# A change to a kernel

A Trainium2 kernel in raw Bass for eight cores. Each change is traced through the code before it is run; then its result is given, and at the end why.

## The inputs

From the reference program:

~~~python
D_MODEL = 2048
BATCH = 4
SEQ = 2048
DEPTH = 2
DEC_BATCH = 32
DEC_SEQ = 1
PAST_LEN = 16384
PAGE_SIZE = 128
N_HEADS = 16
KV_HEADS = 4
HEAD_DIM = 64
GROUP = N_HEADS // KV_HEADS
ATTN_W = N_HEADS * HEAD_DIM
KV_W = KV_HEADS * HEAD_DIM
WINDOW = 128
ATTN_SCALE = HEAD_DIM ** -0.5
NEG_INF = -1e30
N_BUCKETS = 32
MAX_DISTANCE = 128
CONV_W = D_MODEL // 4
CONV_K = 3
POOL_W = D_MODEL // 4
POOL_WINDOWS = (2, 4, 8, 16)
N_POOL_GROUPS = 4
POOL_GROUP = POOL_W // N_POOL_GROUPS
POOL_PREV = 15
IN_W = ATTN_W + 2 * KV_W + 3 * CONV_W + POOL_W
D_FF = 5632
DEEPNORM_ALPHA = (2 * DEPTH) ** 0.25
DEEPNORM_BETA = (8 * DEPTH) ** -0.25
LN_EPS = 1e-5
kernel_name = "hymba_swa_conv_pool_deepnorm_step"
def setup_inputs(seed: int = 0) -> dict:
    key = jax.random.key(seed)
    ks = jax.random.split(key, 24)
    nrm = lambda kk, shape, s=1.0: jax.random.normal(kk, shape, jnp.float32) * s
    wc = min(WINDOW, PAST_LEN)
    return {
        'x_prompt': nrm(ks[0], (BATCH, SEQ, D_MODEL)),
        'x_sample': nrm(ks[1], (DEC_BATCH, DEC_SEQ, D_MODEL)),
        'cache_k': nrm(ks[2], (DEPTH, DEC_BATCH, wc, KV_HEADS, HEAD_DIM)),
        'cache_v': nrm(ks[3], (DEPTH, DEC_BATCH, wc, KV_HEADS, HEAD_DIM)),
        'state_conv': nrm(ks[4], (DEPTH, DEC_BATCH, CONV_K - 1, CONV_W)),
        'state_pool': nrm(ks[5], (DEPTH, DEC_BATCH, POOL_PREV, POOL_W)),
        'state_ffn': nrm(ks[6], (DEPTH, DEC_BATCH, CONV_K - 1, 2 * D_FF)),
        'rel_table': nrm(ks[7], (N_BUCKETS, N_HEADS), 0.5),
        'w_in': nrm(ks[8], (DEPTH, D_MODEL, IN_W), D_MODEL ** -0.5),
        'conv_w': nrm(ks[9], (DEPTH, CONV_K, CONV_W), CONV_K ** -0.5),
        'pool_w': nrm(ks[10], (DEPTH, N_POOL_GROUPS, POOL_GROUP, POOL_GROUP), POOL_GROUP ** -0.5),
        'pool_scale': 1.0 + nrm(ks[11], (DEPTH, POOL_W), 0.1),
        'sinks': nrm(ks[12], (DEPTH, N_HEADS), 0.5),
        'w_o': nrm(ks[13], (DEPTH, D_MODEL, D_MODEL), D_MODEL ** -0.5 * DEEPNORM_BETA),
        'ln1_g': 1.0 + nrm(ks[14], (DEPTH, D_MODEL), 0.02),
        'ln1_b': nrm(ks[15], (DEPTH, D_MODEL), 0.02),
        'w_up': nrm(ks[16], (DEPTH, D_MODEL, 2 * D_FF), D_MODEL ** -0.5),
        'ffn_conv_w': nrm(ks[17], (DEPTH, CONV_K, 2 * D_FF), CONV_K ** -0.5),
        'w_down': nrm(ks[18], (DEPTH, D_FF, D_MODEL), D_FF ** -0.5 * DEEPNORM_BETA),
        'ln2_g': 1.0 + nrm(ks[19], (DEPTH, D_MODEL), 0.02),
        'ln2_b': nrm(ks[20], (DEPTH, D_MODEL), 0.02),
    }
~~~

## The kernel

This version passes the check below. Parts that the changes do not touch are left out, as marked.

~~~python
import contextlib
import math
import numpy as np
import concourse.bass as bass
import concourse.mybir as mybir
from concourse.bass_utils import run_bass_kernel_spmd
F32 = mybir.dt.float32
BF16 = mybir.dt.bfloat16
ALU = mybir.AluOpType
AF = mybir.ActivationFunctionType
AX = mybir.AxisListType
D = 2048
NCH = 16
SEQ = 2048
H = 260
NM = 1024
NP = H + NM
NS = 4
NT = NP + NS
INW = 3584
DFF = 5632
NFT = 88
NHEAD = 16
WIN = 128
ALPHA = 4.0 ** 0.25
SCALE = 64 ** -0.5
EPS = 1e-5
NEG = -1e30
# ... lines 29 to 34 stand in the diff
        self.eng = eng
        self.fn = fn
        self.deps = set()
        self.dma = dma
# ... lines 39 to 47 left out
class Prog:
# ... lines 49 to 58 left out
    def add(self, eng, fn, reads=(), writes=(), dma=False):
# ... lines 60 to 99 left out
    def pe(self, fn, reads=(), writes=()):
        return self.add("pe", fn, reads, writes)
    def act(self, fn, reads=(), writes=()):
        return self.add("act", fn, reads, writes)
    def dve(self, fn, reads=(), writes=()):
        return self.add("dve", fn, reads, writes)
    def dma(self, eng, fn, reads=(), writes=()):
        return self.add(eng, fn, reads, writes, dma=True)
# ... lines 108 to 183 left out
def groups(lo, hi, mx=512):
    n = hi - lo
    k = (n + mx - 1) // mx
    out = []
    base, rem = divmod(n, k)
    a = lo
    for i in range(k):
        b = a + base + (1 if i < rem else 0)
        out.append((a, b))
        a = b
    return out
class SB:
    def __init__(self, name, tile, col0=0):
        self.name, self.t, self.c0 = name, tile, col0
    def ap(self, c, lo, hi, p0=0, p1=128):
        return self.t[p0:p1, c, lo - self.c0:hi - self.c0]
    def res(self, c, lo, hi):
        return [(self.name, c, b) for b in range(lo // 128, (hi - 1) // 128 + 1)]
class _Stop(Exception):
    pass
def build(stop=None, dbg=False):
# ... lines 205 to 207 left out
            raise _Stop()
    nc = bass.Bass("TRN2", target_bir_lowering=False)
    def din(name, shape, dt=F32):
# ... lines 211 to 232 stand in the diff
    ident_d = din("ident", [128, 128])
# ... lines 234 to 251 stand in the diff
        dbg_R2a = dout("dbg_R2a", [128, 8 * (NT - 128)])
        dbg_R2b = dout("dbg_R2b", [128, 3 * NT])
    st = contextlib.ExitStack()
    with st:
        def sb(name, shape, dt=F32):
            return st.enter_context(nc.sbuf_tensor(name, list(shape), dt))
        xT_t = sb("xT", [128, NCH, NT - 128])
        X_t = sb("X", [128, NCH, NT], BF16)
        R2a_t = sb("R2a", [128, 8, NT - 128], BF16)
        R2b_t = sb("R2b", [128, 3, NT], BF16)
        Vt = sb("Vt", [128, 11, 4, 66], BF16)
        NSLAB = 5
        slabs = [sb(f"slab{i}", [128, 16, 128], BF16) for i in range(NSLAB)]
# ... lines 265 to 268 left out
        ident_f = sb("ident_f", [128, 128])
# ... lines 270 to 274 left out
        lnp_s = sb("lnp_s", [128, NCH, 8])
        cw_s = sb("cw_s", [128, 4, 6])
        fcw_s = sb("fcw_s", [128, NFT, 6])
        psc_s = sb("psc_s", [128, 4, 2])
        pw_s = sb("pw_s", [128, 8, 128], BF16)
# ... lines 280 to 283 left out
        stc = sb("stc", [128, 2, 4, 8])
        stp = sb("stp", [128, 2, 4, 60])
        stf = sb("stf", [128, NFT, 8])
        fst = sb("fst", [128, 2 * JB, 6])
        kcT = sb("kcT", [128, NS, 2, 128], BF16)
        veff = sb("veff", [128, NS, 4, 64], BF16)
        cst = sb("cst", [128, 4, 10])
        pst = sb("pst", [128, 4, 75])
# ... lines 292 to 294 left out
        P = Prog(nc)
        xT = SB("xT", xT_t, 128)
        X = SB("X", X_t, 0)
        class R2cls:
            def ap(self, c, lo, hi, p0=0, p1=128):
                if c < 8:
                    return R2a_t[p0:p1, c, lo - 128:hi - 128]
                return R2b_t[p0:p1, c - 8, lo:hi]
            def res(self, c, lo, hi):
                return [("R2", c, b) for b in range(lo // 128, (hi - 1) // 128 + 1)]
        R2 = R2cls()
        state = {"ps": 0, "scr": 0, "slab": 0}
        def ps_next():
            i = state["ps"] % 8
            state["ps"] += 1
            return PSB[i], ("ps", i)
        def scr_next():
            i = state["scr"] % NSCR
            state["scr"] += 1
            return scr[i], ("scr", i)
        def slab_next():
# ... lines 316 to 328 stand in the diff
                rap, rres = rhs(k, lo, hi)
                P.pe(lambda e, k=k, rap=rap: e.matmul(ps[m0:m1, 0:hi - lo], lhsT=sl[:, k, m0:m1], rhs=rap,
                                                       start=(k == 0), stop=(k == nk - 1)),
                     reads=[sres] + rres, writes=[psres])
        def rhsX(k, lo, hi):
# ... lines 334 to 362 stand in the diff
            simple_load(ident_f[:, :], ident_d, "ident_f")
            simple_load(gmask[:, :], gmask_d, "gmask")
            simple_load(keymask[:, :], keymask_d, "keymask")
# ... lines 366 to 372 stand in the diff
            P.dve(lambda e: e.memset(ones_b[:, :], 1.0), writes=["ones_b"])
            P.dve(lambda e: e.memset(ones_f[:, :], 1.0), writes=["ones_f"])
            P.dve(lambda e: e.memset(eps_t[:, :], EPS), writes=["eps"])
# ... lines 376 to 419 stand in the diff
            RIN = (0 if l == 0 else 128, NT)
            RMX = (128 if l == 0 else 256, NT)
# ... lines 422 to 459 stand in the diff
                prev = None
                for (lo, hi) in groups(*RPRE):
                    psg, rg = ps_next()
                    mm_group(psg, rg, slg[0], slg[1], 16, rhsX, lo, hi)
                    psc, rc = ps_next()
                    mm_group(psc, rc, slc[0], slc[1], 16, rhsX, lo, hi)
                    psh, rh = ps_next()
                    mm_group(psh, rh, slh[0], slh[1], 16, rhsX, lo, hi)
                    n = hi - lo
                    gbt, gbr = scr_next()
                    gct, gcr = scr_next()
                    ut, ur = scr_next()
# ... lines 472 to 505 left out
                    if hi == NT:
# ... lines 507 to 510 left out
                        P.dve(lambda e, cs=cs, st0=st0: e.tensor_scalar(out=cs, in0=st0, scalar1=w0, scalar2=None, op0=ALU.mult),
                              reads=["stc", "cw"], writes=["small"])
                        P.dve(lambda e, cs=cs, st1=st1: e.scalar_tensor_tensor(
                            out=cs, in0=st1, scalar=w1, in1=cs, op0=ALU.mult, op1=ALU.add), reads=["stc", "cw", "small"], writes=["small"])
                        P.dve(lambda e, cs=cs, ut=ut, so=so: e.scalar_tensor_tensor(
                            out=cs, in0=ut[:, 2 + so:2 + so + 4], scalar=w2, in1=cs, op0=ALU.mult, op1=ALU.add),
                            reads=[ur, "cw", "small"], writes=["small"])
                        P.dve(lambda e, cs=cs, gbt=gbt, so=so, j=j: e.tensor_tensor(
                            out=R2.ap(j, NP, NT), in0=gbt[:, so:so + 4], in1=cs, op=ALU.mult),
                            reads=[gbr, "small"], writes=R2.res(j, NP, NT))
                        P.dve(lambda e, ut=ut, so=so, j=j: e.tensor_copy(out=cst[:, j, 0:2], in_=ut[:, so:so + 2]),
                              reads=[ur], writes=[("cst", j)])
                        cv_ = cst[:, j, 2:10].rearrange("p (s r) -> p r s", r=2)
# ... lines 524 to 537 stand in the diff
            def pool_body(g, gi):
                wsz = 2 << g
                tp = tps[g]
                psp, rp, lo, hi = tp[gi]
                n = hi - lo
                a0, a0r = scr_next()
                P.act(lambda e, a0=a0, psp=psp, n=n: e.activation(out=a0[:, 16:16 + n], in_=psp[:, 0:n], func=AF.Copy),
# ... lines 545 to 596 left out
                if hi == NT:
# ... lines 598 to 602 left out
                    P.dve(lambda e, pv=pv, sv=sv: e.tensor_copy(out=pv[:, :, 0:14], in_=sv[:, :, 1:15]), reads=["stp"], writes=[("pst", g)])
# ... lines 604 to 609 left out
                    else:
                        P.dve(lambda e, ws_=ws_, sv=sv, wsz=wsz: e.tensor_reduce(out=ws_, in_=sv[:, :, 16 - wsz:15], axis=AX.X, op=ALU.add),
                              reads=["stp"], writes=["small"])
# ... lines 613 to 618 left out
                    ps2, ps2r = ps_next()
                    P.pe(lambda e, ps2=ps2, dsb=dsb, g=g: e.matmul(ps2[:, 0:4], lhsT=pw_s[:, l * 4 + g, :], rhs=dsb[:, 0:4], start=True, stop=True),
                         reads=["small", "pw"], writes=[ps2r])
                    P.act(lambda e, ps2=ps2, g=g: e.activation(
# ... lines 623 to 630 stand in the diff
                        for gen in list(gens):
                            try:
# ... lines 633 to 649 stand in the diff
                    P.dve(lambda e, ps=ps, lo=lo, hi=hi, m=m: e.scalar_tensor_tensor(
                        out=xT.ap(m, lo, hi), in0=xT.ap(m, lo, hi), scalar=ALPHA, in1=ps[:, 0:hi - lo], op0=ALU.mult, op1=ALU.add),
                        reads=[psres] + xT.res(m, lo, hi), writes=xT.res(m, lo, hi))
            stage(f'L{l}_wo1')
            qhead = {}
            for t in range(8):
                gA = 2 * (t // 4)
                hA = 4 * gA + t % 4
# ... lines 658 to 669 stand in the diff
                    P.act(lambda e, ps=ps, lo=lo, hi=hi, c=c: e.activation(out=R2.ap(8 + c, lo, hi), in_=ps[:, 0:hi - lo], func=AF.Copy),
                          reads=[psres], writes=R2.res(8 + c, lo, hi))
                ps, psres = ps_next()
                for k in range(16):
                    P.pe(lambda e, ps=ps, k=k, sl=sl: e.matmul(ps[:, 0:128], lhsT=X.ap(k, NP - 128, NP), rhs=sl[:, k, :], start=(k == 0), stop=(k == 15)),
                         reads=[sres] + X.res(k, NP - 128, NP), writes=[psres])
                ot, otr = scr_next()
                P.act(lambda e, ps=ps, ot=ot: e.activation(out=ot[:, 0:128], in_=ps[:, 0:128], func=AF.Copy), reads=[psres], writes=[otr])
                P.dma("sp", lambda e, ot=ot, c=c: e.dma_start(out=kp[l, :, c * 128:(c + 1) * 128], in_=ot[:, 0:128]), reads=[otr], writes=[("o_kp", l, c)])
                ps, psres = ps_next()
                for k in range(16):
                    P.pe(lambda e, ps=ps, k=k, sl=sl: e.matmul(ps[0:NS, 0:128], lhsT=X.ap(k, NP, NT), rhs=sl[:, k, :], start=(k == 0), stop=(k == 15)),
                         reads=[sres] + X.res(k, NP, NT), writes=[psres])
                ot, otr = scr_next()
                P.act(lambda e, ps=ps, ot=ot: e.activation(out=ot[0:NS, 0:128], in_=ps[0:NS, 0:128], func=AF.Copy), reads=[psres], writes=[otr])
                P.dma("sp", lambda e, ot=ot, c=c: e.dma_start(out=ks[l, :, 127, c * 128:(c + 1) * 128], in_=ot[0:NS, 0:128]), reads=[otr],
                      writes=[("o_ks", l, 9, 1 + c)])
            for s in range(NS):
                P.dve(lambda e, s=s: e.tensor_copy(out=kcT[:, s, :, 0], in_=R2b_t[:, 0:2, NP + s]),
# ... lines 689 to 695 stand in the diff
                    for i, (lo, hi) in enumerate(blk):
                        for k in range(16):
                            P.pe(lambda e, ps=ps, k=k, sl=sl, lo=lo, hi=hi, i=i: e.matmul(
                                ps[0:hi - lo, i * 128:(i + 1) * 128], lhsT=X.ap(k, lo, hi), rhs=sl[:, k, :], start=(k == 0), stop=(k == 15)),
                                reads=[sres] + X.res(k, lo, hi), writes=[psres])
# ... lines 701 to 720 left out
                ot, otr = scr_next()
# ... lines 722 to 727 left out
                ot, otr = scr_next()
# ... lines 729 to 743 left out
            for kvh in range(4):
# ... lines 745 to 814 left out
                def stageC2(atb, dnr, q0, nq):
                    pst_, pstr = ps_next()
                    pstb = pst_[:, :].bitcast(BF16)
                    for i in range(2):
                        P.pe(lambda e, i=i: e.transpose(out=pstb[:, i * 128:i * 128 + nq], in_=atb[0:nq, i * 128:(i + 1) * 128],
                                                        identity=ident_b[0:nq, 0:nq]), reads=[dnr, "ident_b"], writes=[pstr])
# ... lines 821 to 856 left out
                for j in range(4):
# ... lines 858 to 861 left out
                    for s in range(NS):
# ... lines 863 to 866 left out
                    dn, dnr = scr_next()
# ... lines 868 to 870 left out
                    P.dve(lambda e, dn=dn: e.reciprocal(out=dn[ob:ob + 64, 4:8], in_=dn[ob:ob + 64, 0:4]), reads=[dnr], writes=[dnr])
                    P.dve(lambda e, dn=dn, pso=pso: e.tensor_tensor(out=X.ap(h // 2, NP, NT, ob, ob + 64), in0=pso[ob:ob + 64, 0:4],
                                                                    in1=dn[ob:ob + 64, 4:8], op=ALU.mult),
# ... lines 874 to 880 stand in the diff
                    P.dve(lambda e, ps=ps, lo=lo, hi=hi, m=m: e.tensor_tensor(
                        out=xT.ap(m, lo, hi), in0=xT.ap(m, lo, hi), in1=ps[:, 0:hi - lo], op=ALU.add),
                        reads=[psres] + xT.res(m, lo, hi), writes=xT.res(m, lo, hi))
            stage(f'L{l}_wo2')
            def layer_norm(gi_, bi_):
                G = groups(*RMX)
                info = {}
                def stats(gi):
                    lo, hi = G[gi]
                    n = hi - lo
                    ps1, ps1r = ps_next()
                    ps2, ps2r = ps_next()
# ... lines 893 to 911 left out
                def norm(gi):
# ... lines 913 to 941 left out
                    while pend:
# ... lines 943 to 945 left out
                    if gi + 1 < len(G):
                        stats(gi + 1)
                    norm(gi)
# ... lines 949 to 963 stand in the diff
                        n2 = hi - glo
                        phi = min(hi, NP)
                        m = phi - lo
                        cv_pair = []
                        for hv in range(2):
                            tix, sl, sres = hv_info[hv]
                            fw0 = fcw_s[:, tix, l * 3 + 0:l * 3 + 1]
                            fw1 = fcw_s[:, tix, l * 3 + 1:l * 3 + 2]
                            fw2 = fcw_s[:, tix, l * 3 + 2:l * 3 + 3]
                            ps, psres = ps_next()
                            mm_group(ps, psres, sl, sres, 16, rhsX, glo, hi)
                            if glo <= H - 4 and H <= hi:
# ... lines 976 to 987 left out
                            if hi == NT:
                                so2 = NP - glo
                                fi = jj + hv * JB
# ... lines 991 to 1001 left out
                fres = [("fst", i) for i in range(2 * JB)]
                for hv in range(2):
                    t0_ = b * JB + hv * (NFT // 2)
                    svv = stf[:, t0_:t0_ + JB, :].rearrange("p t (s r) -> p t r s", r=2)
                    wv = [fcw_s[:, t0_:t0_ + JB, l * 3 + kk:l * 3 + kk + 1].to_broadcast([128, JB, 4]) for kk in range(3)]
                    us = fst[:, hv * JB:(hv + 1) * JB, 2:6]
                    P.dve(lambda e, hv=hv, svv=svv, wv=wv: e.tensor_tensor(out=cs[:, hv], in0=svv[:, :, 0, :], in1=wv[0], op=ALU.mult),
                          reads=["stf", "fcw"], writes=[str_])
                    P.dve(lambda e, hv=hv, svv=svv, wv=wv: e.tensor_tensor(out=t2[:, hv], in0=svv[:, :, 1, :], in1=wv[1], op=ALU.mult),
                          reads=["stf", "fcw"], writes=[str_])
                    P.dve(lambda e, hv=hv: e.tensor_tensor(out=cs[:, hv], in0=cs[:, hv], in1=t2[:, hv], op=ALU.add), reads=[str_], writes=[str_])
                    P.dve(lambda e, hv=hv, us=us, wv=wv: e.tensor_tensor(out=t2[:, hv], in0=us, in1=wv[2], op=ALU.mult),
                          reads=fres + ["fcw"], writes=[str_])
                    P.dve(lambda e, hv=hv: e.tensor_tensor(out=cs[:, hv], in0=cs[:, hv], in1=t2[:, hv], op=ALU.add), reads=[str_], writes=[str_])
                P.act(lambda e: e.activation(out=cs[:, 0], in_=cs[:, 0], func=AF.Silu), reads=[str_], writes=[str_])
                P.dve(lambda e: e.tensor_tensor(out=R2a_t[:, 0:8, NP - 128:NT - 128], in0=cs[:, 0, 0:8, :], in1=cs[:, 1, 0:8, :], op=ALU.mult),
# ... lines 1018 to 1043 stand in the diff
                        if b == 0:
                            P.dve(lambda e, ps=ps, lo=lo, hi=hi, m=m: e.scalar_tensor_tensor(
                                out=xT.ap(m, lo, hi), in0=xT.ap(m, lo, hi), scalar=ALPHA, in1=ps[:, 0:hi - lo], op0=ALU.mult, op1=ALU.add),
                                reads=[psres] + xT.res(m, lo, hi), writes=xT.res(m, lo, hi))
                        else:
                            P.dve(lambda e, ps=ps, lo=lo, hi=hi, m=m: e.tensor_tensor(
                                out=xT.ap(m, lo, hi), in0=xT.ap(m, lo, hi), in1=ps[:, 0:hi - lo], op=ALU.add),
                                reads=[psres] + xT.res(m, lo, hi), writes=xT.res(m, lo, hi))
# ... lines 1052 to 1054 left out
        try:
            if stop == '__done__':
                raise _Stop()
# ... lines 1058 to 1080 stand in the diff
            allres = list(P.lastw.keys())
            P.dma("sp", lambda e: e.dma_start(out=dbg_xT.rearrange("p (c n) -> p c n", c=NCH), in_=xT_t[:, :, :]), reads=allres, writes=["dbg1"])
            P.dma("pool", lambda e: e.dma_start(out=dbg_X.rearrange("p (c n) -> p c n", c=NCH), in_=X_t[:, :, :]), reads=allres, writes=["dbg2"])
            P.dma("pool", lambda e: e.dma_start(out=dbg_R2a.rearrange("p (c n) -> p c n", c=8), in_=R2a_t[:, :, :]), reads=allres, writes=["dbg3"])
            P.dma("pool", lambda e: e.dma_start(out=dbg_R2b.rearrange("p (c n) -> p c n", c=3), in_=R2b_t[:, :, :]), reads=allres, writes=["dbg4"])
# ... lines 1086 to 1097 left out
def make_in_maps(x_prompt, x_sample, cache_k, cache_v, state_conv, state_pool, state_ffn,
                 rel_table, w_in, conv_w, pool_w, pool_scale, sinks, w_o, ln1_g, ln1_b,
                 w_up, ffn_conv_w, w_down, ln2_g, ln2_b):
    f = lambda a: np.ascontiguousarray(np.asarray(a), dtype=np.float32)
    x_prompt, x_sample = f(x_prompt), f(x_sample)
    cache_k, cache_v = f(cache_k), f(cache_v)
    state_conv, state_pool, state_ffn = f(state_conv), f(state_pool), f(state_ffn)
# ... lines 1105 to 1107 left out
    dist = np.concatenate([qq + 128 - kk, qq - kk], axis=1)
    valid = (dist >= 0) & (dist < WIN)
    bucket = _t5_bucket_np(np.arange(WIN))
    bidx = bucket[np.clip(dist, 0, WIN - 1)]
# ... lines 1112 to 1123 stand in the diff
    for c in range(8):
        b, half = c // 2, c % 2
        if half == 0:
            xh = np.concatenate([np.zeros((H, D), np.float32), x_prompt[b, 0:NM]], 0)
        else:
            xh = x_prompt[b, NM - H:SEQ]
# ... lines 1130 to 1132 left out
        if half == 0:
            cols = np.arange(11 * 128).reshape(11, 128).T
            keymask[cols < H] = NEG
            smask[:] = 0.0
            pos = np.arange(16)
            for g in range(4):
                w = 2 << g
# ... lines 1140 to 1152 stand in the diff
    return in_maps
def assemble(R):
    y_prompt = np.zeros((4, SEQ, D), np.float32)
    y_sample = np.zeros((32, 1, D), np.float32)
    k_prompt = np.zeros((2, 4, 128, 4, 64), np.float32)
    v_prompt = np.zeros((2, 4, 128, 4, 64), np.float32)
    conv_prompt = np.zeros((2, 4, 2, 512), np.float32)
    pool_prompt = np.zeros((2, 4, 15, 512), np.float32)
    ffn_prompt = np.zeros((2, 4, 2, 2 * DFF), np.float32)
    k_sample = np.zeros((2, 32, 128, 4, 64), np.float32)
    v_sample = np.zeros((2, 32, 128, 4, 64), np.float32)
    conv_sample = np.zeros((2, 32, 2, 512), np.float32)
    pool_sample = np.zeros((2, 32, 15, 512), np.float32)
    ffn_sample = np.zeros((2, 32, 2, 2 * DFF), np.float32)
# ... lines 1167 to 1186 stand in the diff
    if "nc" not in _CACHE:
        _CACHE["nc"] = build()
    nc = _CACHE["nc"]
    in_maps = make_in_maps(**inputs)
    res = run_bass_kernel_spmd(nc, in_maps, core_ids=list(range(8)))
    return assemble(res.results)
~~~

## The check

Each version is built for the chip and then run in the instruction-level simulator with its race detector on. The run must end, and the outputs must be finite and agree with the reference within bounds. A version can fail by a data race, a semaphore race, a deadlock, NaN or inf, wrong values, a read of memory that it has not written, or a refusal by the build. The simulator fills memory that was never written with NaN and refuses most reads of bytes that still belong to an earlier tile.

## Change 1, to the kernel above

~~~diff
--- before.py
+++ after.py
@@ -29,6 +29,7 @@
 OQ, OK_, OV, OGB, OGC, OH_, OPIN = 0, 1024, 1280, 1536, 2048, 2560, 3072
 JB = 11
 NBATCH = 4
+ATTNW = 1024
 class _Ins:
     __slots__ = ("eng", "fn", "deps", "dma", "sig", "val", "semi", "pos", "fsz")
     def __init__(self, eng, fn, dma):
@@ -211,22 +212,22 @@
         return nc.dram_tensor(name, list(shape), dt, kind="ExternalInput").ap()
     def dout(name, shape):
         return nc.dram_tensor(name, list(shape), F32, kind="ExternalOutput").ap()
-    xh = din("xh", [NP, D])
-    xs = din("xs", [NS, D])
+    xh = din("xh", [128, NCH, NT])
+    ckT = din("ckT", [2, 128, NS, 2, 128])
     ck = din("ck", [2, NS, 128, 256])
     cv = din("cv", [2, NS, 128, 256])
-    s_conv = din("s_conv", [2, NS * 2, 512])
-    s_pool = din("s_pool", [2, NS * 15, 512])
-    s_ffn = din("s_ffn", [2, NS * 2, 2 * DFF])
-    w_in = din("w_in", [2, D, INW])
-    w_o = din("w_o", [2, D, D])
-    w_up = din("w_up", [2, D, 2 * DFF])
-    w_down = din("w_down", [2, DFF, D])
-    conv_w = din("conv_w", [6, 512])
-    ffn_cw = din("ffn_cw", [6, 2 * DFF])
-    pool_w = din("pool_w", [2, 4, 128, 128])
-    pool_scale = din("pool_scale", [2, 512])
-    lnp = din("lnp", [8, D])
+    s_conv = din("s_conv", [128, 2, 4, 8])
+    s_pool = din("s_pool", [128, 2, 4, 60])
+    s_ffn = din("s_ffn", [2, 128, NFT, 8])
+    w_in = din("w_in", [2, 28, 128, NCH * 128])
+    w_o = din("w_o", [2, 2, NCH, 128, 8 * 128])
+    w_up = din("w_up", [2, NFT, 128, NCH * 128])
+    w_down = din("w_down", [2, NBATCH, NCH, 128, JB * 128])
+    conv_w = din("conv_w", [128, 4, 6])
+    ffn_cw = din("ffn_cw", [128, NFT, 6])
+    pool_w = din("pool_w", [128, 8, 128])
+    pool_scale = din("pool_scale", [128, 4, 2])
+    lnp = din("lnp", [128, NCH, 8])
     sinks = din("sinks", [128, 32])
     tbl = din("tbl", [NHEAD, 128, 256])
     gmask_d = din("gmask", [128, 256])
@@ -234,18 +235,15 @@
     keymask_d = din("keymask", [128, 11])
     smask_d = din("smask", [128, 16])
     prat_d = din("prat", [128, 64])
-    yp = dout("yp", [NM, D])
-    ys = dout("ys", [NS, D])
+    yT = dout("yT", [128, NCH, NM + NS])
     kp = dout("kp", [2, 128, 256])
     vp = dout("vp", [2, 128, 256])
-    convp = dout("convp", [2, 2, 512])
-    poolp = dout("poolp", [2, 15, 512])
-    ffnp = dout("ffnp", [2, 2, 2 * DFF])
     ks = dout("ks", [2, NS, 128, 256])
     vs = dout("vs", [2, NS, 128, 256])
-    convs = dout("convs", [2, NS * 2, 512])
-    pools = dout("pools", [2, NS * 15, 512])
-    ffns = dout("ffns", [2, NS * 2, 2 * DFF])
+    convT = dout("convT", [2, 128, 4, 10])
+    poolT = dout("poolT", [2, 128, 4, 75])
+    ffnT = dout("ffnT", [2, NBATCH, 128, 2 * JB, 6])
+    ffno = dout("ffno", [2, 128, NFT, NS])
     if dbg:
         dbg_xT = dout("dbg_xT", [128, NCH * (NT - 128)])
         dbg_X = dout("dbg_X", [128, NCH * NT])
@@ -316,13 +314,10 @@
             i = state["slab"] % NSLAB
             state["slab"] += 1
             return slabs[i], ("slab", i)
-        def load_slab(pieces, nk):
+        def load_slab(src, nk):
             sl, sres = slab_next()
-            for src, c0 in pieces:
-                ncols = src.shape[1]
-                P.dma("pool", lambda e, sl=sl, src=src, c0=c0, ncols=ncols: e.dma_start(
-                    out=sl[:, 0:nk, c0:c0 + ncols], in_=src.rearrange("(k p) c -> p k c", p=128)),
-                    writes=[sres])
+            P.dma("pool", lambda e: e.dma_start(out=sl[:, 0:nk, :], in_=src.rearrange("p (k c) -> p k c", k=nk)),
+                  writes=[sres])
             return sl, sres
         def mm_group(ps, psres, sl, sres, nk, rhs, lo, hi, m0=0, m1=128):
             for k in range(nk):
@@ -334,29 +329,6 @@
             return X.ap(k, lo, hi), X.res(k, lo, hi)
         def rhsR2(k, lo, hi):
             return R2.ap(k, lo, hi), R2.res(k, lo, hi)
-        def load_T(src, R, C, dst_fn, dres, q="sp"):
-            per = max(1, min(512 // R, 4))
-            pc = 0
-            while pc < C:
-                w = min(512, C - pc)
-                stg, sres = scr_next()
-                P.dma(q, lambda e, stg=stg, pc=pc, w=w: e.dma_start(out=stg[0:R, 0:w], in_=src[:, pc:pc + w]),
-                      writes=[sres])
-                nchunk = w // 128
-                c = 0
-                while c < nchunk:
-                    n = min(per, nchunk - c)
-                    ps, psres = ps_next()
-                    for i in range(n):
-                        P.pe(lambda e, ps=ps, stg=stg, c=c, i=i: e.transpose(
-                            out=ps[:, i * R:(i + 1) * R], in_=stg[0:R, (c + i) * 128:(c + i + 1) * 128],
-                            identity=ident_f[0:R, 0:R]), reads=[sres, "ident_f"], writes=[psres])
-                    dst = dst_fn(pc // 128 + c, n)
-                    P.act(lambda e, ps=ps, dst=dst, n=n: e.activation(
-                        out=dst, in_=ps[:, 0:n * R].rearrange("p (n r) -> p n r", r=R), func=AF.Copy),
-                        reads=[psres], writes=[dres])
-                    c += n
-                pc += w
         try:
             def simple_load(tile_ap, src, res, q="sp"):
                 P.dma(q, lambda e: e.dma_start(out=tile_ap, in_=src), writes=[res])
@@ -366,7 +338,7 @@
             simple_load(smask[:, :], smask_d, "smask")
             simple_load(prat[:, :], prat_d, "prat")
             simple_load(es_s[:, :], sinks, "es")
-            P.dma("pool", lambda e: e.dma_start(out=pw_s[:, :, :], in_=pool_w.rearrange("l g k m -> k (l g) m")),
+            P.dma("pool", lambda e: e.dma_start(out=pw_s[:, :, :], in_=pool_w),
                   writes=["pw"])
             P.act(lambda e: e.activation(out=es_s[:, :], in_=es_s[:, :], func=AF.Exp), reads=["es"], writes=["es"])
             P.dve(lambda e: e.tensor_copy(out=ident_b[:, :], in_=ident_f[:, :]), reads=["ident_f"], writes=["ident_b"])
@@ -376,44 +348,20 @@
             P.dve(lambda e: e.memset(Vt[:, :, :, 64:66], 1.0), writes=["Vt_ones"])
             P.dve(lambda e: e.memset(Vt[:, :, :, 0:64], 0.0), writes=[("Vt", b) for b in range(11)])
             stage('s0')
-            load_T(lnp, 8, D, lambda c, n: lnp_s[:, c:c + n, :], "lnp")
-            load_T(conv_w, 6, 512, lambda c, n: cw_s[:, c:c + n, :], "cw")
-            load_T(ffn_cw, 6, 2 * DFF, lambda c, n: fcw_s[:, c:c + n, :], "fcw")
-            load_T(pool_scale, 2, 512, lambda c, n: psc_s[:, c:c + n, :], "psc")
-            for l in range(2):
-                load_T(s_conv[l], 8, 512, lambda c, n, l=l: stc[:, l, c:c + n, :], "stc")
-                load_T(s_pool[l], 60, 512, lambda c, n, l=l: stp[:, l, c:c + n, :], "stp")
+            simple_load(lnp_s[:, :, :], lnp, "lnp", "act")
+            simple_load(cw_s[:, :, :], conv_w, "cw", "act")
+            simple_load(fcw_s[:, :, :], ffn_cw, "fcw", "act")
+            simple_load(psc_s[:, :, :], pool_scale, "psc", "act")
+            simple_load(stc[:, :, :, :], s_conv, "stc", "act")
+            simple_load(stp[:, :, :, :], s_pool, "stp", "act")
             stage('s1')
-            def load_x_block(src, ntok, col0):
-                for hf in range(4):
-                    stg, sres = scr_next()
-                    P.dma("sp" if hf % 2 == 0 else "pool", lambda e, stg=stg, hf=hf: e.dma_start(out=stg[0:ntok, :], in_=src[:, hf * 512:(hf + 1) * 512]),
-                          writes=[sres])
-                    ps, psres = ps_next()
-                    for i in range(4):
-                        P.pe(lambda e, ps=ps, stg=stg, i=i: e.transpose(
-                            out=ps[:, i * 128:i * 128 + ntok], in_=stg[0:ntok, i * 128:(i + 1) * 128],
-                            identity=ident_f[0:ntok, 0:ntok]), reads=[sres, "ident_f"], writes=[psres])
-                    c0 = hf * 4
-                    src_ps = ps[:, :].rearrange("p (n r) -> p n r", r=128)[:, :, 0:ntok]
-                    wrX = []
-                    for c in range(c0, c0 + 4):
-                        wrX += X.res(c, col0, col0 + ntok)
-                    if col0 >= 128:
-                        wrT = []
-                        for c in range(c0, c0 + 4):
-                            wrT += xT.res(c, col0, col0 + ntok)
-                        P.act(lambda e, src_ps=src_ps, c0=c0: e.activation(
-                            out=xT_t[:, c0:c0 + 4, col0 - 128:col0 - 128 + ntok], in_=src_ps, func=AF.Copy), reads=[psres], writes=wrT)
-                        P.dve(lambda e, c0=c0: e.tensor_copy(
-                            out=X_t[:, c0:c0 + 4, col0:col0 + ntok], in_=xT_t[:, c0:c0 + 4, col0 - 128:col0 - 128 + ntok]), reads=wrT, writes=wrX)
-                    else:
-                        P.act(lambda e, src_ps=src_ps, c0=c0: e.activation(
-                            out=X_t[:, c0:c0 + 4, col0:col0 + ntok], in_=src_ps, func=AF.Copy), reads=[psres], writes=wrX)
-            for b in range(10):
-                load_x_block(xh[b * 128:(b + 1) * 128, :], 128, b * 128)
-            load_x_block(xh[1280:1284, :], 4, 1280)
-            load_x_block(xs[:, :], NS, NP)
+            for lo, hi in ((0, 512), (512, 896), (896, NT)):
+                wr = [r for c in range(NCH) for r in X.res(c, lo, hi)]
+                P.dma("pool", lambda e, lo=lo, hi=hi: e.dma_start(out=X_t[:, :, lo:hi], in_=xh[:, :, lo:hi]), writes=wr)
+            for lo, hi in ((128, 512), (512, 896), (896, NT)):
+                wr = [r for c in range(NCH) for r in xT.res(c, lo, hi)]
+                P.dma("sp", lambda e, lo=lo, hi=hi: e.dma_start(out=xT_t[:, :, lo - 128:hi - 128], in_=xh[:, :, lo:hi]),
+                      writes=wr)
         except _Stop:
             stop = '__done__'
         def layer(l):
@@ -422,38 +370,27 @@
             RPRE = (RMX[0] - 16, NT)
             def lnvec(c, which):
                 return lnp_s[:, c, l * 4 + which:l * 4 + which + 1]
-            load_T(s_ffn[l], 8, 2 * DFF, lambda c, n: stf[:, c:c + n, :], "stf")
+            P.dma("sp", lambda e: e.dma_start(out=stf[:, :, :], in_=s_ffn[l]), writes=["stf"])
+            P.dma("pool", lambda e: e.dma_start(out=kcT[:, :, :, :], in_=ckT[l]), writes=[("kcT", s_) for s_ in range(NS)])
             for s in range(NS):
-                stg, sres = scr_next()
-                P.dma("sp", lambda e, stg=stg, s=s: e.dma_start(out=stg[:, 0:256], in_=ck[l, s]), writes=[sres])
-                ps, psres = ps_next()
-                for c in range(2):
-                    P.pe(lambda e, ps=ps, stg=stg, c=c: e.transpose(
-                        out=ps[:, c * 128:(c + 1) * 128], in_=stg[:, c * 128:(c + 1) * 128], identity=ident_f[:, :]),
-                        reads=[sres, "ident_f"], writes=[psres])
-                P.act(lambda e, ps=ps, s=s: e.activation(
-                    out=kcT[:, s, :, :], in_=ps[:, 0:256].rearrange("p (c k) -> p c k", c=2), func=AF.Copy),
-                    reads=[psres], writes=[("kcT", s)])
                 P.dma("pool", lambda e, s=s: e.dma_start(
                     out=veff[:, s, :, :], in_=cv[l, s].rearrange("k (h d) -> k h d", h=4)), writes=[("veff", s)])
                 P.dma("sp", lambda e, s=s: e.dma_start(out=ks[l, s, 0:127, :], in_=ck[l, s, 1:128, :]),
                       writes=[("o_ks", l, s, 0)])
                 P.dma("sp", lambda e, s=s: e.dma_start(out=vs[l, s, 0:127, :], in_=cv[l, s, 1:128, :]),
                       writes=[("o_vs", l, s, 0)])
-            def proj_tile(pieces, rng, rhs=rhsX, nk=16):
-                sl, sres = load_slab(pieces, nk)
+            def proj_tile(col, rng, rhs=rhsX, nk=16):
+                sl, sres = load_slab(w_in[l, col // 128], nk)
                 outs = []
                 for (lo, hi) in groups(*rng):
                     ps, psres = ps_next()
                     mm_group(ps, psres, sl, sres, nk, rhs, lo, hi)
                     outs.append((ps, psres, lo, hi))
                 return outs
-            def wcols(w, c0, n=128, r0=0, r1=D):
-                return w[l, r0:r1, c0:c0 + n]
             for j in range(4):
-                slg = load_slab([(wcols(w_in, OGB + 128 * j), 0)], 16)
-                slc = load_slab([(wcols(w_in, OGC + 128 * j), 0)], 16)
-                slh = load_slab([(wcols(w_in, OH_ + 128 * j), 0)], 16)
+                slg = load_slab(w_in[l, OGB // 128 + j], 16)
+                slc = load_slab(w_in[l, OGC // 128 + j], 16)
+                slh = load_slab(w_in[l, OH_ // 128 + j], 16)
                 w0 = cw_s[:, j, l * 3 + 0:l * 3 + 1]
                 w1 = cw_s[:, j, l * 3 + 1:l * 3 + 2]
                 w2 = cw_s[:, j, l * 3 + 2:l * 3 + 3]
@@ -524,14 +461,7 @@
                         P.dve(lambda e, cv_=cv_, st1=st1: e.tensor_copy(out=cv_[:, 0, :], in_=st1), reads=["stc"], writes=[("cst", j)])
                         P.dve(lambda e, cv_=cv_, ut=ut, so=so: e.tensor_copy(out=cv_[:, 1, :], in_=ut[:, 2 + so:2 + so + 4]),
                               reads=[ur], writes=[("cst", j)])
-            ps, psres = ps_next()
-            for j in range(4):
-                P.pe(lambda e, ps=ps, j=j: e.transpose(out=ps[0:10, j * 128:(j + 1) * 128], in_=cst[:, j, :], identity=ident_f[:, :]),
-                     reads=[("cst", j), "ident_f"], writes=[psres])
-            ot, otr = scr_next()
-            P.act(lambda e, ot=ot, ps=ps: e.activation(out=ot[0:10, :], in_=ps[0:10, :], func=AF.Copy), reads=[psres], writes=[otr])
-            P.dma("sp", lambda e, ot=ot: e.dma_start(out=convp[l], in_=ot[0:2, :]), reads=[otr], writes=[("o_convp", l)])
-            P.dma("sp", lambda e, ot=ot: e.dma_start(out=convs[l], in_=ot[2:10, :]), reads=[otr], writes=[("o_convs", l)])
+            P.dma("sp", lambda e: e.dma_start(out=convT[l], in_=cst[:, :, :]), reads=[("cst", j) for j in range(4)], writes=[("o_conv", l)])
             stage(f'L{l}_conv')
             tps = {}
             prevp_d = {}
@@ -623,8 +553,8 @@
                         out=R2.ap(4 + g, NP, NT), in_=ps2[:, 0:4], func=AF.Copy, scale=psc_s[:, g, l:l + 1]),
                         reads=[ps2r, "psc"], writes=R2.res(4 + g, NP, NT))
             for gp in (0, 2):
-                tps[gp] = proj_tile([(wcols(w_in, OPIN + 128 * gp), 0)], RPRE)
-                tps[gp + 1] = proj_tile([(wcols(w_in, OPIN + 128 * (gp + 1)), 0)], RPRE)
+                tps[gp] = proj_tile(OPIN + 128 * gp, RPRE)
+                tps[gp + 1] = proj_tile(OPIN + 128 * (gp + 1), RPRE)
                 for gi in range(len(tps[gp])):
                     gens = [pool_body(gp, gi), pool_body(gp + 1, gi)]
                     while gens:
@@ -633,17 +563,10 @@
                                 next(gen)
                             except StopIteration:
                                 gens.remove(gen)
-            ps, psres = ps_next()
-            for g in range(4):
-                P.pe(lambda e, ps=ps, g=g: e.transpose(out=ps[0:75, g * 128:(g + 1) * 128], in_=pst[:, g, :], identity=ident_f[:, :]),
-                     reads=[("pst", g), "ident_f"], writes=[psres])
-            ot, otr = scr_next()
-            P.act(lambda e, ot=ot, ps=ps: e.activation(out=ot[0:75, :], in_=ps[0:75, :], func=AF.Copy), reads=[psres], writes=[otr])
-            P.dma("sp", lambda e, ot=ot: e.dma_start(out=poolp[l], in_=ot[0:15, :]), reads=[otr], writes=[("o_poolp", l)])
-            P.dma("sp", lambda e, ot=ot: e.dma_start(out=pools[l], in_=ot[15:75, :]), reads=[otr], writes=[("o_pools", l)])
+            P.dma("sp", lambda e: e.dma_start(out=poolT[l], in_=pst[:, :, :]), reads=[("pst", g) for g in range(4)], writes=[("o_pool", l)])
             stage(f'L{l}_pool')
             for m in range(NCH):
-                sl, sres = load_slab([(w_o[l, 1024:2048, m * 128:(m + 1) * 128], 0)], 8)
+                sl, sres = load_slab(w_o[l, 1, m], 8)
                 for (lo, hi) in groups(*RMX):
                     ps, psres = ps_next()
                     mm_group(ps, psres, sl, sres, 8, rhsR2, lo, hi)
@@ -658,12 +581,12 @@
                 hB = 4 * (gA + 1) + t % 4
                 qhead[hA] = (t, 0)
                 qhead[hB] = (t, 64)
-                outs = proj_tile([(wcols(w_in, OQ + 64 * hA, 64), 0), (wcols(w_in, OQ + 64 * hB, 64), 64)], RMX)
+                outs = proj_tile(128 * t, RMX)
                 for (ps, psres, lo, hi) in outs:
                     P.act(lambda e, ps=ps, lo=lo, hi=hi, t=t: e.activation(out=R2.ap(t, lo, hi), in_=ps[:, 0:hi - lo], func=AF.Copy),
                           reads=[psres], writes=R2.res(t, lo, hi))
             for c in range(2):
-                sl, sres = load_slab([(wcols(w_in, OK_ + 128 * c), 0)], 16)
+                sl, sres = load_slab(w_in[l, OK_ // 128 + c], 16)
                 for (lo, hi) in groups(*RIN):
                     ps, psres = ps_next()
                     mm_group(ps, psres, sl, sres, 16, rhsX, lo, hi)
@@ -689,7 +612,7 @@
                       reads=R2.res(8, NP, NT) + R2.res(9, NP, NT), writes=[("kcT", s)])
             blocks = [(b * 128, min((b + 1) * 128, NT)) for b in range(RIN[0] // 128, 11)]
             for c in range(2):
-                sl, sres = load_slab([(wcols(w_in, OV + 128 * c), 0)], 16)
+                sl, sres = load_slab(w_in[l, OV // 128 + c], 16)
                 for bi in range(0, len(blocks), 4):
                     ps, psres = ps_next()
                     blk = blocks[bi:bi + 4]
@@ -874,7 +797,7 @@
                           reads=[psor, dnr], writes=X.res(h // 2, NP, NT))
             stage(f'L{l}_attn')
             for m in range(NCH):
-                sl, sres = load_slab([(w_o[l, 0:1024, m * 128:(m + 1) * 128], 0)], 8)
+                sl, sres = load_slab(w_o[l, 0, m], 8)
                 for (lo, hi) in groups(*RMX):
                     ps, psres = ps_next()
                     mm_group(ps, psres, sl, sres, 8, rhsX, lo, hi)
@@ -949,15 +872,15 @@
             layer_norm(0, 1)
             stage(f'L{l}_ln1')
             FG = groups(*RMX)
-            P.dma("sp", lambda e: e.dma_start(out=ffns[l].rearrange("(s r) c -> s r c", r=2)[:, 0, :],
-                                              in_=s_ffn[l].rearrange("(s r) c -> s r c", r=2)[:, 1, :]), writes=[("o_ffns0", l)])
+            P.dma("sp", lambda e: e.dma_start(out=ffno[l].rearrange("p t s -> p (t s)"), in_=stf[:, :, :].rearrange("p t (s r) -> p (t s) r", r=2)[:, :, 1]),
+                  reads=["stf"], writes=[("o_ffno", l)])
             for b in range(NBATCH):
                 for jj in range(JB):
                     pair = b * JB + jj
                     hv_info = []
                     for hv in range(2):
                         tix = pair + hv * (NFT // 2)
-                        sl, sres = load_slab([(wcols(w_up, tix * 128), 0)], 16)
+                        sl, sres = load_slab(w_up[l, tix], 16)
                         hv_info.append((tix, sl, sres))
                     for (lo, hi) in FG:
                         glo = lo - 2
@@ -1018,26 +941,9 @@
                       reads=[str_], writes=[r_ for c_ in range(8) for r_ in R2.res(c_, NP, NT)])
                 P.dve(lambda e: e.tensor_tensor(out=R2b_t[:, 0:3, NP:NT], in0=cs[:, 0, 8:11, :], in1=cs[:, 1, 8:11, :], op=ALU.mult),
                       reads=[str_], writes=[r_ for c_ in range(8, 11) for r_ in R2.res(c_, NP, NT)])
-                for hv in range(2):
-                    colbase = hv * DFF + b * JB * 128
-                    for t0 in range(0, JB, 4):
-                        nt_ = min(4, JB - t0)
-                        ps, psres = ps_next()
-                        for i in range(nt_):
-                            fi = hv * JB + t0 + i
-                            P.pe(lambda e, ps=ps, fi=fi, i=i: e.transpose(out=ps[0:6, i * 128:(i + 1) * 128], in_=fst[:, fi, 0:6], identity=ident_f[:, :]),
-                                 reads=[("fst", fi), "ident_f"], writes=[psres])
-                        ot, otr = scr_next()
-                        P.act(lambda e, ot=ot, ps=ps, nt_=nt_: e.activation(out=ot[0:6, 0:nt_ * 128], in_=ps[0:6, 0:nt_ * 128], func=AF.Copy),
-                              reads=[psres], writes=[otr])
-                        c0 = colbase + t0 * 128
-                        P.dma("sp", lambda e, ot=ot, c0=c0, nt_=nt_: e.dma_start(out=ffnp[l, :, c0:c0 + nt_ * 128], in_=ot[0:2, 0:nt_ * 128]),
-                              reads=[otr], writes=[("o_ffnp", l, c0)])
-                        P.dma("sp", lambda e, ot=ot, c0=c0, nt_=nt_: e.dma_start(
-                            out=ffns[l].rearrange("(s r) c -> s r c", r=2)[:, 1, c0:c0 + nt_ * 128], in_=ot[2:6, 0:nt_ * 128]),
-                            reads=[otr], writes=[("o_ffns", l, c0)])
+                P.dma("sp", lambda e, b=b: e.dma_start(out=ffnT[l, b], in_=fst[:, :, :]), reads=fres, writes=[("o_ffnT", l, b)])
                 for m in range(NCH):
-                    sl, sres = load_slab([(w_down[l, b * JB * 128:(b + 1) * JB * 128, m * 128:(m + 1) * 128], 0)], JB)
+                    sl, sres = load_slab(w_down[l, b, m], JB)
                     for (lo, hi) in FG:
                         ps, psres = ps_next()
                         mm_group(ps, psres, sl, sres, JB, rhsR2, lo, hi)
@@ -1058,23 +964,12 @@
             stage('setup')
             layer(0)
             layer(1)
-            def out_block(col0, ntok, dst):
-                for hf in range(4):
-                    ps, psres = ps_next()
-                    for i in range(4):
-                        c = hf * 4 + i
-                        P.pe(lambda e, ps=ps, c=c, i=i: e.transpose(out=ps[0:ntok, i * 128:(i + 1) * 128], in_=xT.ap(c, col0, col0 + ntok), identity=ident_f[:, :]),
-                             reads=xT.res(c, col0, col0 + ntok) + ["ident_f"], writes=[psres])
-                    ot, otr = scr_next()
-                    if hf % 2 == 0:
-                        P.act(lambda e, ot=ot, ps=ps: e.activation(out=ot[0:ntok, :], in_=ps[0:ntok, :], func=AF.Copy), reads=[psres], writes=[otr])
-                    else:
-                        P.dve(lambda e, ot=ot, ps=ps: e.tensor_copy(out=ot[0:ntok, :], in_=ps[0:ntok, :]), reads=[psres], writes=[otr])
-                    P.dma("sp", lambda e, ot=ot, hf=hf: e.dma_start(out=dst[:, hf * 512:(hf + 1) * 512], in_=ot[0:ntok, :]),
-                          reads=[otr], writes=[("o_y", col0, hf)])
-            for b in range(8):
-                out_block(H + b * 128, 128, yp[b * 128:(b + 1) * 128, :])
-            out_block(NP, NS, ys)
+            for lo, hi in groups(256, NT):
+                a = max(lo, H)
+                for c in range(0, NCH, 8):
+                    P.dma("sp" if c == 0 else "act", lambda e, a=a, hi=hi, c=c: e.dma_start(
+                        out=yT[:, c:c + 8, a - H:hi - H], in_=xT_t[:, c:c + 8, a - 128:hi - 128]),
+                        reads=[r for cc in range(c, c + 8) for r in xT.res(cc, a, hi)], writes=[("o_y", lo, c)])
         except _Stop:
             pass
         if dbg:
@@ -1112,12 +1007,29 @@
     tbl = np.ascontiguousarray(np.transpose(rel_table[bidx], (2, 0, 1)))
     gmask = np.where(valid, 0.0, NEG).astype(np.float32)
     ident = np.eye(128, dtype=np.float32)
+    def slabs(w, nk):
+        r, c = w.shape
+        t = w.reshape(r // (nk * 128), nk, 128, c // 128, 128).transpose(0, 3, 2, 1, 4)
+        return t.reshape(r // (nk * 128), c // 128, 128, nk * 128)
+    def chan(a):
+        return np.ascontiguousarray(a.reshape(a.shape[0], -1, 128).transpose(2, 1, 0))
+    qcols = []
+    for t in range(8):
+        hA = 8 * (t // 4) + t % 4
+        for hh in (hA, hA + 4):
+            qcols += list(range(64 * hh, 64 * hh + 64))
+    cols = np.array(qcols + list(range(ATTNW, INW)))
+    wi, wo, wu, wd = f(w_in), f(w_o), f(w_up), f(w_down)
     shared = {
-        "w_in": f(w_in), "w_o": f(w_o), "w_up": f(w_up), "w_down": f(w_down),
-        "conv_w": f(conv_w).reshape(6, 512), "ffn_cw": f(ffn_conv_w).reshape(6, 2 * DFF),
-        "pool_w": f(pool_w), "pool_scale": f(pool_scale),
-        "lnp": np.ascontiguousarray(np.stack([f(ln1_g)[0], f(ln1_b)[0], f(ln2_g)[0], f(ln2_b)[0],
-                                               f(ln1_g)[1], f(ln1_b)[1], f(ln2_g)[1], f(ln2_b)[1]], 0)),
+        "w_in": np.ascontiguousarray(np.stack([slabs(wi[l][:, cols], 16)[0] for l in range(2)], 0)),
+        "w_o": np.ascontiguousarray(np.stack([slabs(wo[l], 8) for l in range(2)], 0)),
+        "w_up": np.ascontiguousarray(np.stack([slabs(wu[l], 16)[0] for l in range(2)], 0)),
+        "w_down": np.ascontiguousarray(np.stack([slabs(wd[l], JB) for l in range(2)], 0)),
+        "conv_w": chan(f(conv_w).reshape(6, 512)), "ffn_cw": chan(f(ffn_conv_w).reshape(6, 2 * DFF)),
+        "pool_w": np.ascontiguousarray(f(pool_w).reshape(8, 128, 128).transpose(1, 0, 2)),
+        "pool_scale": chan(f(pool_scale)),
+        "lnp": chan(np.stack([f(ln1_g)[0], f(ln1_b)[0], f(ln2_g)[0], f(ln2_b)[0],
+                              f(ln1_g)[1], f(ln1_b)[1], f(ln2_g)[1], f(ln2_b)[1]], 0)),
         "sinks": np.ascontiguousarray(np.broadcast_to(f(sinks).reshape(1, 32), (128, 32))), "tbl": tbl, "gmask": gmask, "ident": ident,
     }
     in_maps = []
@@ -1140,13 +1052,16 @@
                 prat[:, g, :] = (np.float32(w) / np.minimum(pos + 1, w).astype(np.float32))[None, :]
         sl = slice(4 * c, 4 * c + 4)
         m = dict(shared)
+        xall = np.concatenate([xh, x_sample[sl, 0, :]], 0)
+        ckc = np.ascontiguousarray(cache_k[:, sl].reshape(2, NS, 128, 256))
         m.update({
-            "xh": np.ascontiguousarray(xh), "xs": np.ascontiguousarray(x_sample[sl, 0, :]),
-            "ck": np.ascontiguousarray(cache_k[:, sl].reshape(2, NS, 128, 256)),
+            "xh": np.ascontiguousarray(xall.reshape(NT, NCH, 128).transpose(2, 1, 0)),
+            "ck": ckc,
+            "ckT": np.ascontiguousarray(ckc.reshape(2, NS, 128, 2, 128).transpose(0, 4, 1, 3, 2)),
             "cv": np.ascontiguousarray(cache_v[:, sl].reshape(2, NS, 128, 256)),
-            "s_conv": np.ascontiguousarray(state_conv[:, sl].reshape(2, NS * 2, 512)),
-            "s_pool": np.ascontiguousarray(state_pool[:, sl].reshape(2, NS * 15, 512)),
-            "s_ffn": np.ascontiguousarray(state_ffn[:, sl].reshape(2, NS * 2, 2 * DFF)),
+            "s_conv": np.ascontiguousarray(state_conv[:, sl].reshape(2, NS * 2, 4, 128).transpose(3, 0, 2, 1)),
+            "s_pool": np.ascontiguousarray(state_pool[:, sl].reshape(2, NS * 15, 4, 128).transpose(3, 0, 2, 1)),
+            "s_ffn": np.ascontiguousarray(state_ffn[:, sl].reshape(2, NS * 2, NFT, 128).transpose(0, 3, 2, 1)),
             "keymask": keymask, "smask": smask, "prat": np.ascontiguousarray(prat.reshape(128, 64)),
         })
         in_maps.append(m)
@@ -1167,20 +1082,26 @@
     for c in range(8):
         b, half = c // 2, c % 2
         r = R[c]
-        y_prompt[b, half * NM:(half + 1) * NM] = r["yp"]
         sl = slice(4 * c, 4 * c + 4)
-        y_sample[sl, 0] = r["ys"]
+        y = r["yT"].transpose(2, 1, 0).reshape(NM + NS, D)
+        y_prompt[b, half * NM:(half + 1) * NM] = y[:NM]
+        y_sample[sl, 0] = y[NM:]
+        cT = r["convT"].transpose(0, 3, 2, 1).reshape(2, 10, 512)
+        pT = r["poolT"].transpose(0, 3, 2, 1).reshape(2, 75, 512)
+        fT = r["ffnT"].reshape(2, NBATCH, 128, 2, JB, 6).transpose(0, 5, 3, 1, 4, 2).reshape(2, 6, 2 * DFF)
+        fo = r["ffno"].transpose(0, 3, 2, 1).reshape(2, NS, 2 * DFF)
         if half == 1:
             k_prompt[:, b] = r["kp"].reshape(2, 128, 4, 64)
             v_prompt[:, b] = r["vp"].reshape(2, 128, 4, 64)
-            conv_prompt[:, b] = r["convp"]
-            pool_prompt[:, b] = r["poolp"]
-            ffn_prompt[:, b] = r["ffnp"]
+            conv_prompt[:, b] = cT[:, 0:2]
+            pool_prompt[:, b] = pT[:, 0:15]
+            ffn_prompt[:, b] = fT[:, 0:2]
         k_sample[:, sl] = r["ks"].reshape(2, NS, 128, 4, 64)
         v_sample[:, sl] = r["vs"].reshape(2, NS, 128, 4, 64)
-        conv_sample[:, sl] = r["convs"].reshape(2, NS, 2, 512)
-        pool_sample[:, sl] = r["pools"].reshape(2, NS, 15, 512)
-        ffn_sample[:, sl] = r["ffns"].reshape(2, NS, 2, 2 * DFF)
+        conv_sample[:, sl] = cT[:, 2:10].reshape(2, NS, 2, 512)
+        pool_sample[:, sl] = pT[:, 15:75].reshape(2, NS, 15, 512)
+        ffn_sample[:, sl, 0] = fo
+        ffn_sample[:, sl, 1] = fT[:, 2:6]
     return (y_prompt, y_sample, k_prompt, v_prompt, conv_prompt, pool_prompt, ffn_prompt,
             k_sample, v_sample, conv_sample, pool_sample, ffn_sample)
 def kernel(**inputs):
~~~

### Trace

1. Hunks in order.
   - `ATTNW = 1024` is added.
   - DRAM inputs and outputs are redeclared partition-major (`xh`, `ckT`, weights as slabs, `yT`, `convT`, `poolT`, `ffnT`, `ffno`).
   - `load_slab` becomes one pool DMA.
   - `load_T`, `load_x_block` and their PE transposes go. Constants are loaded on the act queue, `X_t` on pool, `xT_t` on sp.
   - `stf` and `kcT` get direct DMAs.
   - `proj_tile` takes a column.
   - The `cst`, `pst`, `fst` transposes become direct stores.
   - `ffno` is stored from `stf`. `yT` is stored from `xT_t`.
   - The host packs and unpacks to match.

2. Do weight slabs land as before? Host `slabs(w, nk)` gives [row block, column tile, p, k, m], and the kernel reads `"p (k c) -> p k c"` into `sl[:, 0:nk, :]`. For w_in, 2048/(16·128)=1, so `[0]` leaves [28,128,2048], as declared. For w_o with nk=8 there are two row blocks; `w_o[l, 1, m]` is rows 1024 to 2047 and `w_o[l, 0, m]` rows 0 to 1023. w_down gives 5632/1408=4 blocks, 16 tiles and 1408 columns. w_up gives 88 tiles. Shapes and contents agree.

3. Column tiles of w_in: K is 1024/128=8, V 10, gates 12 and 16, h 20, pool 24, and the last tile is 27. For Q, the host has `hA = 8 * (t // 4) + t % 4`. The kernel has `gA = 2 * (t // 4)`, `hA = 4 * gA + t % 4`, the same value, and hB = hA+4. t=0 gives heads 0,4; t=5 gives 9,13; t=7 gives 11,15. The columns of hA fill 0 to 63 and those of hB fill 64 to 127, matching `qhead`. The later host reuse of `cols` for `keymask` comes after `shared` is built, so it changes nothing.

4. Activations. `xall` has 1284+4=1288=NT rows; `.transpose(2, 1, 0)` gives [128,16,1288]. X is loaded in 0:512, 512:896, 896:1288. Its resource blocks are 0-3, 4-6 and 7-10, so each block has one writer and block 10 covers 1280 to 1287. xT starts at column 128, tile column 0, and ends at tile column 1160, its width. The fp32 to bf16 cast is issued from pool, and the Trainium skill's DMA page ties casting to GpSimd (SWDGE). The xT load on sp casts nothing. Does the removed ACT to DVE chain leave X without a producer edge? No: `writes=wr` carries the same `X.res` names that `rhsX` reads.

5. Small constants. `chan` gives [128, C/128, rows]: cw [128,4,6], fcw [128,88,6], psc [128,4,2], lnp [128,16,8]. State conv transposed (3,0,2,1) is [128,2,4,8] and state pool is [128,2,4,60]. pool_w is [k, lg, m]. Each is fp32 to fp32 on act, except `pw` on pool, which casts. Resource names "lnp", "cw", "fcw", "psc", "stc" and "stp" are those the readers name. ACT is a legal HWDGE issuer. How `Prog` assigns semaphores to an act DMA lies in lines 60 to 99, not shown; `add` receives engine and `dma=True` separately.

6. `kcT`: host `ckc.reshape(2, NS, 128, 2, 128).transpose(0, 4, 1, 3, 2)` is [l, p, s, c, k], equal to the former transpose of each `ck` chunk. One pool DMA writes all four `("kcT", s)`. The DVE copy into `kcT[:, s, :, 0]` writes the same name afterwards, so it has a WAW edge. Layer 1's load writes those names too, which orders it after their recorded layer 0 users.

7. `stf`: host transpose (0,3,2,1) gives [2,128,88,8], inner index (s r). The layer 1 reload writes "stf", and the new `ffno` DMA declares `reads=["stf"]`, so the reload follows that store.

8. `ffno` access pattern: after the split, t has step 8 and s step 2 with count 4. Since 4·2=8 they merge into 352 elements of step 2, and index 1 picks r=1. The output is 352 contiguous elements per partition. That is 128·352=45,056 one-element descriptors, 2,816 plus one per engine over 16, far below 65,535. The skill's DMA page says a strided last dim lowers to one descriptor per element, a cost rather than an illegality. Whether the builder adds a check of its own on such a pattern is not shown.

9. Direct stores of states. `cst` has 10 columns and its readers name all four `("cst", j)`. `pst` has 75, with all `("pst", g)` named. `fst` is [128,22,6] and `fres` names 22 entries. The old transposes read the same whole ranges, so no unwritten byte is newly exposed. `fst` is rewritten in batch b+1 under `("fst", fi)`, which creates a WAR edge on the DMA's `reads=fres`. Layer 1's writes to `cst` are ordered likewise, by `writes=[("cst", j)]`.

10. Final store. `groups(256, 1288)` is three groups of 344: 256:600, 600:944, 944:1288. `a` is 260, then 600, 944. Output columns are 0:340, 340:684, 684:1028, and 1028 = NM+NS. Source columns 132:472 up to 816:1160 stay inside. The c halves 0:8 and 8:16 are disjoint. Reads name `xT.res(cc, a, hi)`; first group blocks 2 to 4, last 7 to 10. The layer's additions and normalisation write xT under the same names.

11. Host unpacking. yT transposed is [1028,16,128], flattened to channels; rows 1024 on are samples. ffnT becomes [2,6,hv,b,j,p], channel hv·5632+b·1408+j·128+p, matching `tix = b*JB+jj+44*hv`. ffno gives [2,4,88,128], assigned to slot 0; `fT[:, 2:6]` goes to slot 1. conv rows 2:10 are (s r), and pool rows 15:75 reshape to (s, 15).

12. Did removed blocks initialise something read later? `load_T` and `load_x_block` wrote stale but finite values into `scr` and the banks. If a conv or pool body read a halo column such as `ut[:, 0:2]` or `a0[:, 0:16]` before filling it, that read could now meet bytes never written. Those fills lie in lines 472 to 505 and 545 to 596, left out; no printed line shows an unfilled read. Printed matmuls start with `start=(k == 0)` or `start=True`, so stale PSUM does not enter them. The slabs are read only over `0:nk`, the written range.

13. Engine neighbours: on PE and ACT the transposes and evacuations disappear together with their bank uses, leaving no orphan reader. `simple_load(ident_f...)` stays, and `ident_b` copies it. `in_maps` no longer supplies `xs`, and no declaration asks for it.

14. No printed line yields a fault. The riskiest new access is the strided `stf` read for `ffno`, ordered by `reads=["stf"]` against the reload and merging exactly by strides 8 and 2. Residual doubts are a builder check on that pattern, act-queue DMA bookkeeping and unseen scratch halos. The forecast is a pass.

Verdict before the run: it passes the check (chance of passing: 79 in 100).

### Result

The version was refused by the build.

~~~text
ValueError: Your last dimension for stf ap.ap=[[704, 128], [2, 352]] isn't contiguous! This results in O(n) DMAs for 1 element each. Fix or silence with `dma_start(..., allow_slow_non_contiguous=True)` or `with nc.allow_non_contiguous_dma(reason=...)`, which add [1, 1] padding
  line 981, in build: P.emit()
  line 184, in emit: block.sync(lambda e: run("sp", e))
  line 184, in <lambda>: block.sync(lambda e: run("sp", e))
  line 170, in run: bi = getattr(engobj, name)(*a_, **k_)
~~~

## Trying a fix

Step 8 worked out the refused pattern but took it for a cost. The message names `stf`: its row is 88·8 = 704 elements over 128 partitions, and `"p t (s r) -> p (t s) r"` with `[:, :, 1]` leaves 352 elements at step 2. In a raw Bass kernel such as this, the build refuses a last dimension that is not contiguous unless the call or its context allows it. The `ffno` DMA added by the change set this off; the old code took that slot from HBM `s_ffn`, whose rows ran contiguously over channels. A repair has to give the DMA unit-step rows on both sides and still deliver r=1 to the host. Storing all of `stf` and picking r=1 in `assemble` does this without a new engine instruction or scratch tile. The other printed DMAs added by the change end in a unit step.

~~~diff
--- before.py
+++ after.py
@@ -244,5 +244,5 @@
     poolT = dout("poolT", [2, 128, 4, 75])
     ffnT = dout("ffnT", [2, NBATCH, 128, 2 * JB, 6])
-    ffno = dout("ffno", [2, 128, NFT, NS])
+    ffno = dout("ffno", [2, 128, NFT, NS * 2])
     if dbg:
         dbg_xT = dout("dbg_xT", [128, NCH * (NT - 128)])
@@ -873,5 +873,5 @@
             stage(f'L{l}_ln1')
             FG = groups(*RMX)
-            P.dma("sp", lambda e: e.dma_start(out=ffno[l].rearrange("p t s -> p (t s)"), in_=stf[:, :, :].rearrange("p t (s r) -> p (t s) r", r=2)[:, :, 1]),
+            P.dma("sp", lambda e: e.dma_start(out=ffno[l], in_=stf[:, :, :]),
                   reads=["stf"], writes=[("o_ffno", l)])
             for b in range(NBATCH):
@@ -1090,5 +1090,5 @@
         pT = r["poolT"].transpose(0, 3, 2, 1).reshape(2, 75, 512)
         fT = r["ffnT"].reshape(2, NBATCH, 128, 2, JB, 6).transpose(0, 5, 3, 1, 4, 2).reshape(2, 6, 2 * DFF)
-        fo = r["ffno"].transpose(0, 3, 2, 1).reshape(2, NS, 2 * DFF)
+        fo = r["ffno"].transpose(0, 3, 2, 1).reshape(2, NS, 2, 2 * DFF)[:, :, 1]
         if half == 1:
             k_prompt[:, b] = r["kp"].reshape(2, 128, 4, 64)
~~~

Both sides become [128, 88, 8] with unit step, 704 contiguous elements per partition, so the refusal goes. `stf` is wholly written by its load, and `reads=["stf"]` still orders the store before layer 1's reload. On the host [2, 8, 88, 128] reshapes to [2, 4, 2, 11264], and index 1 gives the old slot 0 value. Later sp stores and the act and pool DMAs may not have been emitted yet, so a hidden second refusal is the main risk. Chance of passing: 84 in 100.

The patched version passed the check.

The run confirms that two unit-step sides lift the refusal and that picking r=1 on the host gives the right values; the patched version was not run on a chip. The patch cures the fault with no added order, since `reads=["stf"]` stays. It stores 704 elements per partition instead of 352, so r=0 travels too. The try's "has to" was too strict: the message also offers `allow_slow_non_contiguous=True`, which would silence the refusal and keep the step of 2. The forecast's emission order rests on left-out lines; the pass shows no second refusal.

## Why change 1 failed

The rule that decides comes from the message: in a raw Bass kernel such as this, the builder refuses a `dma_start` whose last dimension is not contiguous unless the call or its context allows it, and the new `ffno` line has neither. The index `1` after the split removes the only dimension of step 1. Before the change the store also selected one of two rows, but with `[:, 1, :]` in DRAM and c innermost, so its last dimension kept step 1.

On a chip. The build refuses this version, so no program exists and nothing reaches a chip.

The trace in hindsight. Step 8 derived "352 elements of step 2" and then filed it as "a cost rather than an illegality", which does not hold for this build. It had counted 2,816 descriptors plus one per engine against 65,535, a different limit from the one that decides here. Step 14 ranked this access as the riskiest, but weighed it by its `reads=["stf"]` ordering and by the merge of strides 8 and 2, and kept a builder check only as a residual doubt. Its statement that no printed line yields a fault was false, since the printed `ffno` line does.

The scratch doubt of step 12 was not borne out: the patched version has the same removed blocks and passed the check. The layout arithmetic of steps 2 to 7 and 9 to 11 holds on recount.

To carry over. When a change slices or rearranges an operand of a DMA, write out the last [step, count] pair that remains. In a raw Bass kernel this builder refuses a last dimension that is not contiguous, such as the step of 2 here, unless the call or its context allows it, even when the descriptor count is far below 65,535 per engine.
